# A change to a kernel

A Trainium2 kernel in Tile. Each change is traced through the code before it is run; then its result is given, and at the end why.

## The inputs

From the reference program:

~~~python
D_MODEL = 1024
BATCH = 1
SEQ = 128
DEPTH = 2
DEC_BATCH = 1
DEC_SEQ = 512
PAST_LEN = 128
GRID_W = 64
N_MOD = 9
D_FF = 2816
EPS = 1e-6
POOL_GROUPS = 4
POOL_GW = 64
POOL_W = POOL_GROUPS * POOL_GW
POOL_WINDOWS = (2, 4, 8, 16)
SGU_GROUPS = 4
SGU_GW = 64
SGU_W = SGU_GROUPS * SGU_GW
CHUNK = 128
MLA_HEADS = 8
QK_NOPE = 64
QK_ROPE = 32
V_HEAD = 64
Q_LORA = 256
KV_LORA = 128
MLA_W = MLA_HEADS * V_HEAD
ROPE_THETA = 10000.0
Q_BLOCK = 128
CONV_W = 256
CONV_K = 3
N_BRANCH = 4
IN_WIDTHS = (POOL_W, SGU_W, SGU_W, Q_LORA, KV_LORA, QK_ROPE, CONV_W, CONV_W, CONV_W)
IN_SPLITS = tuple(int(v) for v in np.cumsum(IN_WIDTHS)[:-1])
D_IN = int(sum(IN_WIDTHS))
kernel_name = 'hybrid_diffusion_parallel_mixer_step'
_drawn_inputs = setup_inputs
def setup_inputs(seed: int = 0) -> dict:
    key = jax.random.key(seed)
    ks = iter(jax.random.split(key, 40))
    def nrm(shape, scale):
        return jax.random.normal(next(ks), shape, jnp.float32) * scale
    def gain(shape):
        return 1.0 + nrm(shape, 0.02)
    D, L = D_MODEL, DEPTH
    return {
        'x_prompt': nrm((BATCH, SEQ, D), 1.0),
        'x_sample': nrm((DEC_BATCH, DEC_SEQ, D), 1.0),
        'cache_ckv': nrm((DEC_BATCH, DEPTH, PAST_LEN, KV_LORA), 1.0),
        'cache_krope': nrm((DEC_BATCH, DEPTH, PAST_LEN, QK_ROPE), 1.0),
        'c': nrm((DEC_BATCH, D), 1.0),
        'c_ctx': nrm((D,), 1.0),
        'w_mod': nrm((L, D, N_MOD * D), 0.5 * D ** -0.5),
        'b_mod': nrm((L, N_MOD * D), 0.01),
        'g_pre': gain((L, 3, D)),
        'g_post': gain((L, 3, D)),
        'w_ffn_gu': nrm((L, 2, D, 2 * D_FF), D ** -0.5),
        'w_ffn_dn': nrm((L, 2, D_FF, D), D_FF ** -0.5),
        'w_in': nrm((L, D, D_IN), D ** -0.5),
        'w_pool': nrm((L, POOL_GROUPS, POOL_GW, POOL_GW), POOL_GW ** -0.5),
        'pool_scale': gain((L, POOL_W)),
        'g_sgu': gain((L, SGU_W)),
        'w_sgu': nrm((L, SGU_GROUPS, CHUNK, CHUNK), CHUNK ** -0.5),
        'b_sgu': 1.0 + nrm((L, SGU_GROUPS, CHUNK), 0.01),
        'g_q': gain((L, Q_LORA)),
        'w_uq': nrm((L, Q_LORA, MLA_HEADS * (QK_NOPE + QK_ROPE)), Q_LORA ** -0.5),
        'g_kv': gain((L, KV_LORA)),
        'w_ukv': nrm((L, KV_LORA, MLA_HEADS * (QK_NOPE + V_HEAD)), KV_LORA ** -0.5),
        'conv_w': nrm((L, CONV_K, CONV_W), CONV_K ** -0.5),
        'w_br_pool': nrm((L, POOL_W, D), POOL_W ** -0.5),
        'w_br_sgu': nrm((L, SGU_W, D), SGU_W ** -0.5),
        'w_br_mla': nrm((L, MLA_W, D), MLA_W ** -0.5),
        'w_br_conv': nrm((L, CONV_W, D), CONV_W ** -0.5),
        'w_gate': nrm((L, D, N_BRANCH * D), D ** -0.5),
        'b_gate': nrm((L, N_BRANCH * D), 0.01),
        'w_o': nrm((L, D, D), D ** -0.5),
    }
def setup_inputs(seed=0):
    import zlib
    import numpy as np
    out = dict(_drawn_inputs(seed))
    spreads = {}
    factors = {'cache_ckv': 8.0,
     'cache_krope': 8.0,
     'b_mod': 2.977,
     'g_post': 5.329,
     'pool_scale': 8.0,
     'g_sgu': 8.0,
     'b_sgu': 8.0,
     'g_q': 8.0,
     'g_kv': 2.87,
     'b_gate': 8.0}
    for name, (base, spread) in spreads.items():
        noise = np.random.default_rng([zlib.crc32(name.encode()), seed]).standard_normal(out[name].shape)
        drawn = base * np.exp(spread * noise) if base else spread * noise
        out[name] = __import__('jax').numpy.asarray(drawn.astype(out[name].dtype))
    for name, factor in factors.items():
        out[name] = (out[name] * factor).astype(out[name].dtype)
    return out
~~~

## The kernel

This version passes the check below. Parts that the changes do not touch are left out, as marked.

~~~python
from contextlib import ExitStack
import numpy as np
import concourse.bass as bass
import concourse.tile as tile
from concourse import mybir
from concourse.masks import make_identity
F32 = mybir.dt.float32
F32R = mybir.dt.float32r
BF16 = mybir.dt.bfloat16
I32 = mybir.dt.int32
AF = mybir.ActivationFunctionType
ALU = mybir.AluOpType
AX = mybir.AxisListType
P = 128
DEPTH = 2
D = 1024
KC = 8
TP = 128
TS = 512
T = TP + TS
HW = T // 2
# ... lines 22 to 26 left out
HK = KC // 2 * P
# ... lines 28 to 31 left out
PADW = 672
PO, SO = 8, 152
PTW = 5 * 256
WN = max(4 * NK + 2 * 1152 + 2 * PTW + T, 6 * T + 7 * PADW, 8 * T + 2 * 1280)
# ... lines 36 to 45 left out
class Task:
    def __init__(self, name, fn, units=(), side=0, gen=(None, 0), ahead=2, flush=True):
        self.name, self.fn, self.units, self.side, self.gen, self.ahead = name, fn, units, side, gen, ahead
        self.flush = flush
class Piece:
    def __init__(self, kind, gate, up, env):
# ... lines 52 to 58 stand in the diff
        self.n = 0
    def nm(self, s):
        self.n += 1
        return f"{s}_{self.n}"
    def setup(self):
        tc, nc, ctx, a = self.tc, self.nc, self.ctx, self.a
        pool = lambda name, bufs, **kw: ctx.enter_context(tc.tile_pool(name=name, bufs=bufs, **kw))
# ... lines 66 to 91 left out
        self.d_sc = self.dram.tile([P, 2, D], F32, name="d_sc")
        self.d_x = self.dram.tile([P, KC, T], F32, name="d_x")
        self.d_f = self.dram.tile([KC, P, T], F32, name="d_f")
        self.d_acc = self.dram.tile([KC, P, T], F32, name="d_acc")
    def ps(self):
        return self.psum.tile([P, 2, 512], F32, tag="ps", name=self.nm("ps"))
    def t3(self):
        return self.tp.tile([P, HW], F32, tag="t3", name=self.nm("t3"), bufs=5)
    def t6(self):
        return self.tp.tile([P, T], F32, tag="t6", name=self.nm("t6"), bufs=4)
    def s6(self):
        return self.tp.tile([P, T], F32, tag="s6", name=self.nm("s6"), bufs=3)
    def slot(self, s, dt):
        return self.slots.tile([P, KC, T], dt, tag=s, name=self.nm("slot" + s))
    def unit_tile(self, small, w, dt, tag):
        if small:
            return self.sp.tile([P, 256], dt, tag="s" + tag, name=self.nm("s" + tag),
                                bufs=2 if tag == "raw" else 3)[:, :w]
        return self.wp.tile([P, 1024], dt, tag=tag, name=self.nm(tag))[:, :w]
    def advance(self, small, upto, later=None):
# ... lines 112 to 115 left out
        if small and self.sp is None:
            return
        while st["split"] < min(n, upto):
            self.fetch(small)
            r = st["raw"].pop(0)
            if isinstance(r, Piece):
                st["out"].append(self.make_piece(r))
                st["split"] += 1
# ... lines 124 to 126 left out
            lo = self.unit_tile(small, w, F32R, "wl")
            if later is None:
                self.split(h, lo, r)
            else:
                nc.scalar.copy(h, r)
                later.append(lambda h=h, lo=lo, r=r: nc.vector.tensor_sub(lo, r, h.bitcast(F32)))
            st["out"].append((h, lo))
            st["split"] += 1
    def fetch(self, small):
        st = self.streams[small]
        while st["dma"] < min(st["limit"], st["split"] + (2 if small else 3)):
            ap = st["plan"][st["dma"]]
            if isinstance(ap, Piece):
                if ap.kind == "b":
                    e = ap.env
                    e["g"] = self.unit_tile(False, 2 * HK, F32, "raw")
                    e["u"] = self.fp.tile([P, 2 * HK], F32, tag="ru", name=self.nm("ru"), bufs=2)
                    self.nc.sync.dma_start(e["g"], ap.gate)
                    self.nc.sync.dma_start(e["u"], ap.up)
# ... lines 146 to 149 left out
            self.nc.sync.dma_start(r, ap)
            st["raw"].append(r)
            st["dma"] += 1
    def make_piece(self, p):
        nc = self.nc
        e = p.env
# ... lines 156 to 178 stand in the diff
    def flush(self):
        later, self.later = self.later, []
        for f in later:
            f()
    def run(self, tasks):
        self.later = []
        small = lambda u: not isinstance(u, Piece) and u.shape[-1] <= 256
        self.streams = [dict(plan=[u for t in tasks for u in t.units if small(u) == k],
                             dma=0, split=0, get=0, raw=[], out=[]) for k in (False, True)]
# ... lines 188 to 191 left out
        for t in tasks:
            ws = []
            for u in t.units:
                st = self.streams[small(u)]
                st["get"] += 1
                self.advance(small(u), st["get"])
                ws.append(st["out"].pop(0))
            if t.units:
                for k in (True, False):
                    self.advance(k, self.streams[k]["get"] + t.ahead)
            if t.flush:
# ... lines 203 to 211 stand in the diff
        for k in range(n):
            (sh, sl), (mh, ml) = sts[k], mvs[k]
            nc.tensor.matmul(out, sh, mh, start=(k == 0), stop=False)
            nc.tensor.matmul(out, sh, ml, start=False, stop=False)
            nc.tensor.matmul(out, sl, mh, start=False, stop=(k == n - 1))
    def proj(self, ps, w, nk, mv, halves=(0, 1), k0=0, first=True, last=True):
        self.projs([(ps, w)], nk, mv, halves, k0, first, last)
    def projs(self, pw, nk, mv, halves, k0=0, first=True, last=True, hook=None):
        mh, ml = mv
        nc = self.nc
        for k in range(nk):
            if hook is not None:
                hook(k)
            ws = slice(k * P, (k + 1) * P)
            for ps, (wh, wl) in pw:
                for i, (st, m) in enumerate(((wh, mh), (wl, mh), (wh, ml))):
                    for hf in halves:
                        nc.tensor.matmul(ps[:, hf, :HW], st[:, ws], m[:, k0 + k, hf * HW:(hf + 1) * HW],
                                         start=(first and k == 0 and i == 0),
                                         stop=(last and k == nk - 1 and i == 2))
    def rsqrt(self, y, src, v, tmp, scale, v2=lambda t: t):
        nc = self.nc
        k = LN2 * 2.0 ** -23
        nc.scalar.activation(v2(v), src, AF.Identity, bias=self.eps[:], scale=scale)
        nc.scalar.activation(tmp, v.bitcast(I32), AF.Exp, bias=self.rsb[:, 1:2], scale=-k)
        nc.scalar.activation(y, v.bitcast(I32), AF.Exp, bias=self.rsb[:, 0:1], scale=-0.5 * k)
        yield
        nc.vector.scalar_tensor_tensor(tmp, tmp, -0.5, v, op0=ALU.mult, op1=ALU.mult)
        nc.vector.scalar_tensor_tensor(y, tmp, 1.5 + 1.67e-4, y, op0=ALU.add, op1=ALU.mult)
        nc.vector.scalar_tensor_tensor(tmp, y, -0.5, v, op0=ALU.mult, op1=ALU.mult)
        nc.vector.tensor_mul(tmp, tmp, y)
        nc.vector.scalar_tensor_tensor(y, tmp, 1.5, y, op0=ALU.add, op1=ALU.mult)
        yield
    def rms_steps(self, y, ssq, scale):
        nc = self.nc
        n = ssq.shape[-1]
        ps = self.ps()
        for i in range(n // HW):
            nc.tensor.matmul(ps[:, i, :HW], self.ones, ssq[:, i * HW:(i + 1) * HW], start=True, stop=True)
        if n == HW:
            return self.rsqrt(y, ps[:, 0, :HW], self.t3(), self.t3(), scale)
        return self.rsqrt(y, ps[:, :, :HW], self.t6(), self.t6(), scale,
                          lambda t: t.rearrange("p (a b) -> p a b", a=2))
    def rms_r(self, y, ssq, scale):
        for _ in self.rms_steps(y, ssq, scale):
            pass
    def cond_silu(self):
        self.sc = self.fp.tile([P, 2, D], F32, tag="sc", name=self.nm("sc"))
        self.nc.sync.dma_start(self.sc, self.d_sc)
    def mods(self, todo, bufs=2):
        nc, a = self.nc, self.a
        loads = []
        def load(i):
            if i < len(todo):
                l, s, c = todo[i]
                wm = self.fp.tile([P, D], F32, tag="wm", name=self.nm("wm"), bufs=bufs)
                nc.sync.dma_start(wm, a["w_mod"][l, s * KC + c])
                loads.append(wm)
        for i in range(bufs - 1):
            load(i)
        yield
        for i, (l, s, c) in enumerate(todo):
            load(i + bufs - 1)
# ... lines 275 to 281 stand in the diff
            if c == KC - 1:
                self.section_done(l, s)
            yield
    def section_done(self, l, s):
        nc = self.nc
        which, st = s % 3, s // 3
        m = self.mod[l][:, s * KC:(s + 1) * KC, :]
        if which == 1:
            g = self.par[l][:, C_GPRE + st * KC:C_GPRE + (st + 1) * KC]
            for j in range(2):
                nc.vector.scalar_tensor_tensor(self.co[l][:, st, :, j], m[:, :, j], 1.0, g,
                                               op0=ALU.add, op1=ALU.mult)
        elif which == 2:
            g = self.par[l][:, C_GPOST + st * KC:C_GPOST + (st + 1) * KC]
            for j in range(2):
                nc.vector.scalar_tensor_tensor(self.co[l][:, 3 + st, :, j], m[:, :, j],
                                               0.5 if st == 1 else 0.25, g,
                                               op0=ALU.mult, op1=ALU.mult)
    def segs(self, hf):
        return ((0, TP, 0), (TP, HW, 1)) if hf == 0 else ((HW, T, 1),)
    def chain(self, hf, ahead, kind, post=None, pre=None, out=None):
# ... lines 303 to 307 left out
        def scaled(src, c, r):
            if c >= KC:
                return None
            t = self.t3()
            nc.gpsimd.tensor_mul(t, src[:, c, s], r)
            return t
        def square(c, q):
            nc.scalar.activation(acc if c == 0 else q, self.x[:, c, s], AF.Square)
            if c:
                (nc.vector if ahead or c % 4 == 0 else nc.gpsimd).tensor_add(acc, acc, q)
        if post is not None:
# ... lines 319 to 321 left out
            self.rms_r(r1, self.ssq[:, s], 0.25 / D)
            solo = lambda c: pre is None and not ahead and c in (0, 3)
# ... lines 324 to 358 left out
        def first(c):
# ... lines 360 to 399 left out
    def evac_branch(self, ps, c, hf, prev):
# ... lines 401 to 407 left out
        def squares():
            if c == 0:
                nc.scalar.activation(ssq[:, s], f[:, c, s], AF.Square)
            else:
                q = self.t3()
# ... lines 413 to 415 left out
    def boundary(self, prev, cur, post, pre):
        tasks = []
        def begin():
            prev["tail_begin"]()
            self.ssq, self.acc, self.R = self.s6(), self.s6(), self.s6()
            self.hn = prev["hn"]() if prev["hn"] is not None else None
            for hf in (0, 1):
                self.gens[hf] = self.chain(hf, hf == fst, kind, post, pre, self.a["y"] if pre is None else None)
        def switch():
            prev["end"]()
            if pre is not None:
                self.h = self.hn
                cur["switch"]()
        def finish():
            for _ in self.gens[snd]:
                pass
            if cur is not None:
                cur["begin"]()
        kind = prev["kind"] + (cur["kind"] if cur is not None else "")
        fst, snd = (0, 1) if kind in ("MF", "F") else (1, 0)
        tasks.append(Task("b_begin", begin))
# ... lines 437 to 439 left out
        steps = STEPS["tail " + kind]
        for mk, n in zip(tail, steps):
            t = mk(snd)
            t.gen = (fst, n)
            tasks.append(t)
        tasks.append(Task("b_switch", switch, gen=(fst, 99)))
        if cur is None:
            tasks.append(Task("b_fin", finish))
            return tasks
        tasks.append(cur["pair"](fst, snd))
        steps = STEPS["head " + kind]
        for mk, n in zip(cur["head"][2:], steps):
            t = mk(fst)
            t.gen = (snd, n)
            tasks.append(t)
        tasks.append(Task("b_fin", finish))
        rest = [cur["pair"](snd, None)] + [mk(snd) for mk in cur["head"][2:]]
# ... lines 457 to 471 stand in the diff
            self.side = None
            if mod_todo:
                self.cond_silu()
                self.side = self.mods(mod_todo)
            S["act"] = None
        def spill():
            nc.gpsimd.dma_start(self.d_x, self.x)
            self.gens["sums"] = sums()
        def tail_begin():
            self.f = self.slot(self.fs, F32)
            self.x = self.slot(self.xs, F32)
            fst = slice(HW, T)
# ... lines 484 to 486 left out
            for c in range(KC):
                nc.gpsimd.dma_start(self.f[:, c, fst], self.d_f[c][:, fst])
            src = a["x"] if first else self.d_x
            nc.gpsimd.dma_start(self.x[:, :, fst], src[:, :, fst])
            for c in range(KC):
                nc.gpsimd.dma_start(self.f[:, c, snd], self.d_f[c][:, snd])
            nc.gpsimd.dma_start(self.x[:, :, snd], src[:, :, snd])
        def sums():
            sa, sb = (self.slots.tile([P, 4, KC // 2, HW], F32R, tag=t, name=self.nm("s")) for t in (self.xs, self.fs))
            S["S"] = [(sa[:, i], sb[:, i]) for i in range(4)]
            one, two = slice(0, HW), slice(HW, T)
            f = lambda t: t.bitcast(F32)
            dve = nc.vector
            for k in range(KC // 2):
                a1, a2, s31, s24 = (self.t6() for _ in range(4))
                for d, c in ((a1, k), (a2, KC // 2 + k)):
                    nc.gpsimd.tensor_add(d, f(self.h[0][:, c, :]), f(self.h[1][:, c, :]))
                dve.tensor_sub(s31[:, two], a1[:, two], a2[:, two])
                dve.tensor_sub(s31[:, one], a1[:, one], a1[:, two])
                dve.tensor_sub(s24[:, one], s31[:, two], a1[:, one])
                dve.tensor_add(s24[:, two], a2[:, one], s24[:, one])
                yield
                v = lambda t: t.rearrange("p (a b) -> p a b", a=2)
                for i, t in ((2, s24), (0, s31)):
# ... lines 511 to 517 stand in the diff
                more = isinstance(self.streams[False]["plan"][got], Piece)
                ahead = lambda n: self.advance(False, got + (n if more else max(1, n - 1)))
                xx, zy = self.ps(), self.ps()
                X, Z, Y = xx[:, 0, :HW], zy[:, 0, :HW], zy[:, 1, :HW]
                S3, S1, S2, S4 = S["S"]
                quarter = lambda r, k: [x[:, k * KC // 2:(k + 1) * KC // 2, r * HW:(r + 1) * HW] for x in self.h]
                def product(o, a, w, part, new):
                    n = KC // 2
                    for k in range(n):
                        ws = slice(part * HK + k * P, part * HK + (k + 1) * P)
# ... lines 528 to 568 stand in the diff
                    pass
            self.side = None
            self.ph.close()
        def gate_out(jj, ps, halves):
            t = S["t", jj, halves] = self.t6()
            for v, p in self.views(t, ps, halves):
                nc.scalar.activation(v, p, AF.Tanh, scale=0.5)
                nc.vector.scalar_tensor_tensor(v, v, 1.0, p, op0=ALU.add, op1=ALU.mult)
        def up_out(jj, ps, halves):
            t = S["t", jj, halves]
            for v, p in self.views(t, ps, halves):
                nc.vector.tensor_mul(v, v, p)
            s = slice(halves[0] * HW, (halves[-1] + 1) * HW)
            h, lo = (x[:, jj, s] for x in S["act"])
            self.later.append(lambda: self.split(h, lo, t[:, s]))
        def new_act(j):
            if S.get("part") != j:
# ... lines 586 to 605 stand in the diff
                p0, p1 = self.ps(), self.ps()
                self.projs([(p0, w0), (p1, w1)], KC, self.h, (hf,),
                           hook=lambda k: self.step(snd, snd is not None and k == KC // 2))
# ... lines 609 to 618 stand in the diff
            head.append(lambda hf, j=j: gate(j, j, (hf,)))
            head.append(lambda hf, j=j: up(j, j, (hf,)))
        mid = []
        if first:
            def first_fn(*ws):
                p = [self.ps() for _ in ws]
                self.projs(list(zip(p, ws)), KC, self.h, (0, 1), hook=self.first_hook)
                self.advance(False, 5)
                self.st.close()
                begin()
                self.gens["sums"] = sums()
                new_act(0)
                gate_out(0, p[0], (0, 1))
# ... lines 632 to 641 stand in the diff
                if j >= NJ - ntail:
                    tail.append(lambda hf, j=j, jj=jj: gate(j, jj, (hf,)))
                    tail.append(lambda hf, j=j, jj=jj: up(j, jj, (hf,)))
# ... lines 645 to 683 stand in the diff
        if len(halves) == 2:
            return [(t.rearrange("p (a b) -> p a b", a=2), ps[:, :, :HW])]
        hf = halves[0]
        return [(t[:, hf * HW:(hf + 1) * HW], ps[:, hf, :HW])]
    def mixer(self, l):
        a, nc = self.a, self.nc
        par = self.par[l]
        iu = {n: a["w_in"][l, i] for i, n in enumerate(IN_UNITS)}
        M = {}
        dve, act, pool = nc.vector, nc.scalar, nc.gpsimd
        two = lambda t: t.rearrange("p (a b) -> p a b", a=2)
        def switch():
            self.ph = ExitStack()
            M["p"] = self.ph.enter_context(self.tc.tile_pool(name=self.nm("mix"), bufs=1))
            self.sp = M["p"]
            self.streams[True]["limit"] = len(self.streams[True]["plan"]) * (l + 1) // DEPTH
            M["Z"] = M["p"].tile([P, WN], F32, tag="W", name=self.nm("Z"))
        def begin():
            pool.dma_start(self.d_x, self.x)
            sa = M["A"] = self.slots.tile([P, KC * T], F32, tag=self.xs, name=self.nm("sa"))
# ... lines 704 to 706 left out
            sb = self.slots.tile([P, KC * T], F32R, tag=self.fs, name=self.nm("sb"))
# ... lines 708 to 711 left out
            M["uc"] = M["p"].tile([P, TP], F32, tag="uc", name=self.nm("uc"))
            for b in (0, 3):
                M["br", b] = [M["p"].tile([P, 2, T], F32R, tag=f"br{b}{i}", name=self.nm("br")) for i in range(2)]
            M["ck"], M["kr"] = sa[:, 0:NK], sa[:, NK:2 * NK]
            self.gens["norms"] = norms()
            pool.dma_start(M["ck"][:, TP:TP + 128], a["c_ckv"][l])
            pool.dma_start(M["kr"][64:96, TP:TP + 128], a["c_kr"][l])
        def raw_out(name, o, ps, hf):
            s = slice(hf * HW, (hf + 1) * HW)
            Z = M["Z"]
            act.copy(Z[:, o + s.start:o + s.stop], ps[:, hf, :HW])
            sq = {"ckv": 0, "cq0": T, "cq1": T}.get(name)
            if sq is not None:
                d = Z[:, Z_SQ + sq + s.start:Z_SQ + sq + s.stop]
                if name == "cq1":
                    q = self.t3()
# ... lines 728 to 732 left out
            def fn(w):
                ps = self.ps()
                self.proj(ps, w, KC, self.h, (hf,))
                raw_out(name, o, ps, hf)
            return Task("in_" + name, fn, (iu[name],))
        def pair(hf, snd):
            def fn(w0, w1):
                p0, p1 = self.ps(), self.ps()
                self.projs([(p0, w0), (p1, w1)], KC, self.h, (hf,),
                           hook=lambda k: self.step(snd, snd is not None and k == KC // 2))
                raw_out("ckv", Z_KV, p0, hf)
                raw_out("kr", Z_KR, p1, hf)
# ... lines 745 to 756 left out
            def fn(w):
                ps = self.ps()
                self.proj(ps, w, KC, self.h, (hf,))
                x = zp_buf(cc)
                if hf == 1:
                    pads(x)
                for d, sl in padded(x, hf):
                    act.copy(x[:, d], ps[:, hf, sl])
# ... lines 765 to 769 left out
        def norms():
            Z, ck, kr = M["Z"], M["ck"], M["kr"]
# ... lines 772 to 794 left out
        def rope(dst, src, segs, eng=dve):
            t1, t2 = self.t6(), self.t6()
# ... lines 797 to 805 left out
        def windows(cc):
            x = zp_buf(cc)
            s1, s2, ic = (M["Z"][:, Z_T + i * PADW:Z_T + (i + 1) * PADW] for i in range(3))
            pool.dma_start(ic, a["icnt"][cc])
            pool.tensor_add(s1[:, 1:PADW], x[:, 0:PADW - 1], x[:, 1:PADW])
            if cc == 0:
                pool.tensor_add(s2[64:128, 2:PADW - 1], s1[64:128, 1:PADW - 2], s1[64:128, 3:PADW])
            else:
                pool.tensor_add(s2[:, 2:PADW - 1], s1[:, 1:PADW - 2], s1[:, 3:PADW])
                pool.tensor_add(s1[:, 4:PADW - 3], s2[:, 2:PADW - 5], s2[:, 6:PADW - 1])
                pool.tensor_add(s2[64:128, 8:PADW - 7], s1[64:128, 4:PADW - 11], s1[64:128, 12:PADW - 3])
            lo, hi = PO, PADW - PO
            pool.tensor_mul(ic[0:64, lo:hi], s1[0:64, lo:hi], ic[0:64, lo:hi])
            pool.tensor_mul(ic[64:128, lo:hi], s2[64:128, lo:hi], ic[64:128, lo:hi])
# ... lines 820 to 826 left out
        def pool_out(cc):
            def fn(w):
                ps = self.ps()
                d = [M["br", 0][i][:, cc:cc + 1, :] for i in range(2)]
                self.proj(ps, [x[:, cc * P:(cc + 1) * P] for x in w], 1, d)
                gain = par[:, C_PSC + cc:C_PSC + cc + 1]
                h, lo = (two(x[:, 0, :]) for x in d)
                act.activation(h, ps[:, :, :HW], AF.Identity, scale=gain)
                dve.scalar_tensor_tensor(lo, ps[:, :, :HW], gain, h.bitcast(F32), op0=ALU.mult, op1=ALU.subtract)
# ... lines 836 to 839 left out
            def fn(w):
                hs = (0, 1) if hf is None else (hf,)
                ps = self.ps()
                self.proj(ps, w, KC, self.h, hs)
                for k in hs:
                    for d, sl in padded(None, k):
                        act.copy(conv_buf(0)[:, d], ps[:, k, sl])
            return Task("in_zc", fn, (iu[f"zc{cc}"],), gen=("norms", n))
        def in_zx(cc, hf, n=0):
            def fn(w):
                hs = (0, 1) if hf is None else (hf,)
                ps = self.ps()
                self.proj(ps, w, KC, self.h, hs)
                z, x = conv_buf(0), conv_buf(1)
                if hf != 0:
                    pads(x)
                for k in hs:
                    for d, sl in padded(None, k):
                        dve.tensor_mul(x[:, d], z[:, d], ps[:, k, sl])
                if hf == 1:
                    return
                y = z
                lo, hi = PO, PADW - PO
                tap = lambda k: par[:, C_CONV + k * 2 + cc:C_CONV + k * 2 + cc + 1]
                dve.tensor_scalar_mul(y[:, lo:hi], x[:, lo - 1:hi - 1], tap(0))
                dve.scalar_tensor_tensor(y[:, lo:hi], x[:, lo:hi], tap(1), y[:, lo:hi],
                                         op0=ALU.mult, op1=ALU.add)
                dve.scalar_tensor_tensor(y[:, lo:hi], x[:, lo + 1:hi + 1], tap(2), y[:, lo:hi],
                                         op0=ALU.mult, op1=ALU.add)
# ... lines 869 to 879 left out
        def att_begin():
            W = M["p"].tile([P, WN], F32R, tag="W", name=self.nm("W"))
# ... lines 882 to 901 left out
        def gate(c, i):
            def fn(w):
                ps = self.ps()
                self.proj(ps, w, KC, self.h)
                G[c, i] = t = self.t6()
                act.activation(two(t), ps[:, :, :HW], AF.Tanh, scale=0.5,
                               bias=self.bg[:, l, i * KC + c:i * KC + c + 1])
            return Task("mgate", fn, (a["w_gate"][l, i, c],))
# ... lines 910 to 945 left out
            def fn(w):
                ps = self.ps()
                self.proj(ps, w, 2, M["cqn"])
                qf = self.t6()
                act.copy(two(qf)[0:64], ps[0:64, :, :HW])
                rope(qf, ps[:, :, :HW], ((0, 0, T),))
                self.split(M["q"][0], M["q"][1], qf[0:96])
            return Task("a_q", fn, (a["w_att"][l, hp][:, e * 256:(e + 1) * 256],))
        def a_k(hp):
            def fn(w):
                wh, wl = w
                ps = self.ps()
                for hf in range(2):
                    s = slice(hf * NK // 2, (hf + 1) * NK // 2)
                    self.mm3(ps[:, hf, :NK // 2], [(wh, wl)], [(M["ckvT"][0][:, s], M["ckvT"][1][:, s])])
                for e in range(2):
                    src = ps[64 * e:64 * e + 64, :, :NK // 2]
                    khv, klv = (two(x)[0:64] for x in M["kt"][e])
                    act.copy(khv, src)
                    dve.tensor_sub(klv, src, khv.bitcast(F32))
            return Task("a_k", fn, (a["w_att"][l, hp][:, 512:640],))
        def a_v(hp):
            def fn(w):
                wh, wl = w
                for tl0, n in ((0, 4), (4, 2)):
                    ps = self.ps()
                    pv = ps.rearrange("p a (b c) -> p (a b) c", c=256)
                    for i in range(n):
                        s = slice((tl0 + i) * P, (tl0 + i + 1) * P)
                        self.mm3(pv[:, i, :P], [(M["ckvT"][0][:, s], M["ckvT"][1][:, s])], [(wh, wl)])
                    for e in range(2):
                        vh, vl = (x[:, tl0:tl0 + n, 128 * e:128 * e + 64] for x in M["v"])
                        src = pv[:, 0:n, 64 * e:64 * e + 64]
                        act.copy(vh, src)
                        dve.tensor_sub(vl, src, vh.bitcast(F32))
# ... lines 981 to 996 left out
        def a_score(hp, e, part):
            def fn():
                qh, ql = M["q"]
                kh, kl = M["kt"][e]
                pt = pts(part)
                todo = []
                for qi in range(2):
                    ps = self.ps()
                    b = TP + (2 * part + qi) * P
                    qs = slice(b, b + P)
                    for hf in range(2):
                        s = slice(TP + hf * HW, TP + (hf + 1) * HW)
                        self.mm3(ps[:, hf, :HW], [(qh[:, qs], ql[:, qs])], [(kh[:, s], kl[:, s])])
                    todo.append((pt[qi], ps[:, :, :HW]))
                if part == 0:
                    ps = self.ps()
                    self.mm3(ps[:, 0, :TP], [(qh[:, :TP], ql[:, :TP])], [(kh[:, :TP], kl[:, :TP])])
                    todo.append((pt[2], ps[:, 0, :TP]))
                softmax(todo)
            return Task("a_score", fn)
        def a_tr(hp, e, part):
            def fn():
                pt = pts(part)
                pth, ptl = M["PT"]
                for j0, n in ((0, 3), (3, 2)):
                    ps = self.ps()
                    pv = ps.rearrange("p a b -> p (a b)")
                    for j in range(j0, j0 + n):
                        for qi in range(2):
                            o = (j - j0) * 256 + qi * P
                            nc.tensor.transpose(pv[:, o:o + P], pt[qi][:, j * P:(j + 1) * P], self.ident)
                    w = n * 256
                    outs = [(pth[:, j0 * 256:j0 * 256 + w], ptl[:, j0 * 256:j0 * 256 + w], pv[:, :w])]
                    if j0 and part == 0:
                        nc.tensor.transpose(pv[:, w:w + P], pt[2], self.ident)
                        outs.append((*M["PC"], pv[:, w:w + P]))
                    for h, lo, src in outs:
                        act.copy(h, src)
                    for h, lo, src in outs:
                        dve.tensor_sub(lo, src, h.bitcast(F32))
            return Task("a_tr", fn)
        def a_pv(hp, e, part):
            def fn():
                pth, ptl = M["PT"]
                vh, vl = M["v"]
                vs = slice(64 * e, 64 * e + P)
                ps = self.ps()
                self.mm3(ps[:, 0, :256], [(vh[:, j + 1, vs], vl[:, j + 1, vs]) for j in range(5)],
                         [(pth[:, j * 256:(j + 1) * 256], ptl[:, j * 256:(j + 1) * 256]) for j in range(5)])
                rows = slice(64 * e, 64 * e + 64)
                b = TP + part * 256
                if part == 0:
                    self.mm3(ps[:, 1, :P], [(vh[:, 0, vs], vl[:, 0, vs])],
                             [M["PC"]])
                act.copy(M["att"][rows, hp, b:b + 256], ps[rows, 0, :256])
                if part == 0:
                    act.copy(M["att"][rows, hp, 0:TP], ps[rows, 1, :P])
            return Task("a_pv", fn)
        fill = []
# ... lines 1056 to 1062 stand in the diff
        steps = [(hp, e, part) for hp in range(4) for e in range(2) for part in range(2)]
        mid += [a_k(0), a_q(0, 0), Task("in_u", lambda w: in_u(w, 0), (iu["u0"],)), a_v(0), fill.pop(0)]
        mid.append(a_score(*steps[0]))
        for n, (hp, e, part) in enumerate(steps):
            f = fill[2 * n:2 * n + 2]
            mid += f[:1]
            mid.append(a_tr(hp, e, part))
            nxt = steps[n + 1] if n + 1 < len(steps) else None
            if nxt:
                keys = nxt[2] == 1 and nxt[1] == 1 and nxt[0] < 3
                mid.append(a_score(*nxt))
            mid += f[1:] if nxt else [Task("in_u", lambda w: in_u(w, 1), (iu["u1"],))]
            if nxt and keys:
                mid.append(a_k(nxt[0] + 1))
            mid.append(a_pv(hp, e, part))
            if nxt and nxt[2] == 1 and n + 2 < len(steps):
                mid.append(a_q(*steps[n + 2][:2]))
            if e == 1 and part == 1 and hp < 3:
                mid.append(a_v(hp + 1))
# ... lines 1082 to 1086 left out
        def in_u(w, cc):
            ps = self.ps()
            self.proj(ps, w, KC, self.h)
            if cc:
                act.copy(two(u_parts(1)[0][1]), ps[:, :, :HW])
                return
            c, s = (p[1] for p in u_parts(0))
            act.copy(c, ps[:, 0, :TP])
            act.copy(s[:, 0:HW - TP], ps[:, 0, TP:HW])
            act.copy(s[:, HW - TP:], ps[:, 1, :HW])
        def att_end():
            W = M["p"].tile([P, WN], F32R, tag="W", name=self.nm("W"))
# ... lines 1099 to 1101 left out
            for i in range(4):
                self.split(M["br", 2][0][:, i, :], M["br", 2][1][:, i, :], M["att"][:, i, :])
        def in_v(w0, w1):
# ... lines 1105 to 1121 left out
            for i in range(5):
                s, r = slice(i * 256, (i + 1) * 256), st[:, 1, i:i + 1]
                h, lo = (x[:, s] for x in M["vn"])
# ... lines 1125 to 1179 left out
            def fn(w):
                ps = self.ps()
                self.proj(ps, w, KC, M["mh"], (hf,))
                self.evac_branch(ps, c, hf, False)
# ... lines 1184 to 1190 left out
    def build(self):
# ... lines 1192 to 1195 left out
        self.side = None
        def start():
            self.st = ExitStack()
            sp = self.st.enter_context(self.tc.tile_pool(name="st", bufs=1))
# ... lines 1200 to 1250 left out
            def dot(s, c, j):
                junk = sp.tile([P, D], BF16, tag="junk", name=self.nm("junk"), bufs=1)
# ... lines 1253 to 1264 left out
            def squares():
                sums = (acc, self.s6())
                for c in range(KC):
                    q = sums[c] if c < 2 else self.t6()
                    nc.scalar.activation(q, self.x[:, c, :], AF.Square)
                    if c > 1:
                        nc.vector.tensor_add(sums[c % 2], sums[c % 2], q)
                nc.vector.tensor_add(acc, *sums)
            def hi(c):
                h = hs[c] = self.t6()
                nc.gpsimd.tensor_mul(h, self.x[:, c, :], r)
                for b, e, cd in ((0, TP, 0), (TP, T, 1)):
                    nc.scalar.activation(h[:, b:e], h[:, b:e], AF.Identity, bias=mod[:, c, cd:cd + 1],
                                         scale=co[:, 0, c, cd:cd + 1])
                nc.scalar.copy(self.h[0][:, c, :], h)
            def lo(c):
                nc.vector.tensor_sub(self.h[1][:, c, :], hs.pop(c), self.h[0][:, c, :].bitcast(F32))
            squares()
            silu()
            rs = self.rms_steps(r, acc, 1.0 / D)
            next(rs)
# ... lines 1286 to 1288 left out
            next(rs)
            def hook(k):
# ... lines 1291 to 1300 left out
                if 0 <= k + 1 < KC:
                    lo(k + 1)
                if k == KC - 1:
                    nc.sync.dma_start(self.d_sc, sc)
            hook(-3)
            hook(-2)
            for f in subs:
                f()
# ... lines 1309 to 1316 stand in the diff
        for l in range(DEPTH):
            for st in range(3):
                if st == 1:
                    m = self.mixer(l)
                    cur = dict(kind="M", head=m["head"], pair=m["pair"], mid=m["mid"], tail=m["tail"],
                               switch=m["switch"], begin=m["begin"],
                               tail_begin=m["tail_begin"], end=m["end"], between=m["between"], hn=lambda m=m: m["M"]["mh"])
                else:
# ... lines 1325 to 1331 stand in the diff
                prev, pl = cur, (l, st)
        tasks += self.boundary(prev, None, pl, None)
        self.run(tasks)
def body(tc, a):
    with ExitStack() as ctx:
        with tc.manual_schedule():
# ... lines 1338 to 1354 left out
def _icnt_table():
    t = np.zeros((2, P, PADW), np.float32)
    for g, w in enumerate((2, 4, 8, 16)):
# ... lines 1358 to 1442 left out
~~~

## The check

Each version is built for the chip and then run in the instruction-level simulator with its race detector on. The run must end, and the outputs must be finite and agree with the reference within bounds. A version can fail by a data race, a semaphore race, a deadlock, NaN or inf, wrong values, a read of memory that it has not written, or a refusal by the build. The simulator fills memory that was never written with NaN and refuses most reads of bytes that still belong to an earlier tile. Tile gives a tile its slot at its first write; tiles of one tag take their slots in the order in which the code first writes them, while other ready work may be reordered; a deadlock over slots is found when the kernel is built.

## Change 1, to the kernel above

~~~diff
--- before.py
+++ after.py
@@ -52,7 +52,7 @@
         self.kind, self.gate, self.up, self.env = kind, gate, up, env
 def pieces(gate, up):
     env = {}
-    return tuple(Piece(k, gate, up, env) for k in ("b", "2", "u", "g"))
+    return tuple(Piece(k, gate, up, env) for k in ("b", "t", "u", "4"))
 class Kernel:
     def __init__(self, tc, ctx, a):
         self.tc, self.nc, self.ctx, self.a = tc, tc.nc, ctx, a
@@ -156,23 +156,28 @@
         g, u = e["g"], e["u"]
         one, two = slice(0, HK), slice(HK, 2 * HK)
         add = nc.gpsimd.tensor_add
-        if p.kind == "2":
+        if p.kind == "4":
             h, lo = (self.fp.tile([P, HK], F32R, tag=t, name=self.nm(t)) for t in ("wh2", "wl2"))
-            self.split(h, lo, e["t2"])
+            self.split(h, lo, g[:, two])
             return h, lo
+        if p.kind == "b":
+            t = e["t"] = self.fp.tile([P, 2 * HK], F32, tag="wt", name=self.nm("wt"))
+            add(t[:, one], g[:, one], u[:, one])
+            add(t[:, two], t[:, one], u[:, two])
+            add(u[:, one], u[:, one], u[:, two])
         h = self.unit_tile(False, 2 * HK, F32R, "wh")
         lo = self.unit_tile(False, 2 * HK, F32R, "wl")
-        self.split(h, lo, u if p.kind == "u" else g)
+        self.split(h, lo, {"b": g, "t": e["t"], "u": u}[p.kind])
         if p.kind == "b":
-            t2 = e["t2"] = self.fp.tile([P, HK], F32, tag="wt", name=self.nm("wt"))
-            add(g[:, one], g[:, one], u[:, one])
-            add(t2, g[:, one], u[:, two])
-            add(u[:, one], u[:, one], u[:, two])
-            add(g[:, two], g[:, two], t2)
+            add(g[:, two], g[:, two], e["t"][:, two])
         return h, lo
     def split(self, h, lo, src):
         self.nc.scalar.copy(h, src)
         self.nc.vector.tensor_sub(lo, src, h.bitcast(F32))
+    def mod_steps(self, n):
+        for _ in range(n):
+            if self.side is not None:
+                next(self.side, None)
     def step(self, name=None, k=0):
         for _ in range(k):
             next(self.gens[name], None)
@@ -203,9 +208,7 @@
                 self.flush()
             self.step(*t.gen)
             t.fn(*ws)
-            for _ in range(t.side):
-                if self.side is not None:
-                    next(self.side, None)
+            self.mod_steps(t.side)
     def mm3(self, out, sts, mvs):
         nc = self.nc
         n = len(sts)
@@ -275,7 +278,7 @@
             wm = loads.pop(0)
             ch = s * KC + c
             for j in range(2):
-                junk = self.fp.tile([P, D], BF16, tag="junk", name=self.nm("junk"), bufs=1)
+                junk = self.t6().bitcast(BF16)[:, :D]
                 nc.vector.tensor_tensor_reduce(
                     junk, wm, self.sc[:, j, :], 0.5, self.par[l][:, C_BMOD + ch:C_BMOD + ch + 1],
                     ALU.mult, ALU.add, self.mod[l][:, ch, j:j + 1])
@@ -457,15 +460,15 @@
         for i, t in enumerate(rest):
             tasks.append(t)
             if i in cur["between"]:
-                n, more = cur["between"][i]
-                t.gen = ("norms", n)
+                name, n, more = cur["between"][i]
+                t.gen = (name, n)
                 tasks += more
         return tasks
     def ffn(self, l, st, mod_todo, first=False):
         a, nc = self.a, self.nc
         wg = a["w_gu"][2 * l + st // 2]
         wd = a["w_dn"][2 * l + st // 2]
-        S = {}
+        S, sides = {}, {}
         def begin():
             self.ph = ExitStack()
             self.fp = self.ph.enter_context(self.tc.tile_pool(name=self.nm("ffn"), bufs=1))
@@ -511,7 +514,7 @@
                     self.split(sa[:, i:i + 2, k, :], sb[:, i:i + 2, k, :], v(t))
                 yield
         def block(j, jj):
-            def fn(wb, w2, wu, wg2):
+            def fn(wb, wt, wu, w4):
                 if jj == 0:
                     new_act(j)
                 got = self.streams[False]["get"]
@@ -528,41 +531,41 @@
                         for i, (x, y) in enumerate(((0, 0), (1, 0), (0, 1))):
                             nc.tensor.matmul(o, w[x][:, ws], a[y][:, k, :], start=(new and k == 0 and i == 0),
                                              stop=(k == n - 1 and i == 2), skip_group_check=not new)
-                t, u = self.t6(), self.t6()
+                t, u = self.t6(), self.t3()
                 one, two = slice(0, HW), slice(HW, T)
-                k1, k2, k5 = self.t3(), self.t3(), self.t3()
+                k2, k5 = self.t3(), self.t3()
                 product(X, quarter(0, 0), wb, 0, True)
-                nc.scalar.copy(k1, X)
+                nc.scalar.copy(Z, X)
                 self.flush()
-                product(Z, quarter(0, 1), wb, 1, True)
-                nc.vector.tensor_add(t[:, one], k1, Z)
+                product(Y, S1, wt, 0, True)
+                nc.scalar.copy(k5, Y)
+                product(X, S2, wt, 1, False)
+                nc.scalar.copy(k2, X)
+                product(Z, quarter(0, 1), wb, 1, False)
                 ahead(1)
-                if self.side is not None:
-                    next(self.side, None)
-                product(X, S2, w2, 0, False)
-                nc.scalar.copy(k2, X)
                 e1, e2 = self.t3(), self.t3()
-                nc.scalar.activation(e1, t[:, one], AF.Tanh, scale=0.5)
-                nc.vector.scalar_tensor_tensor(t[:, one], e1, 1.0, t[:, one], op0=ALU.add, op1=ALU.mult)
-                product(Y, S1, wg2, 0, True)
-                nc.scalar.copy(k5, Y)
+                nc.scalar.activation(e1, Z, AF.Tanh, scale=0.5)
+                nc.vector.scalar_tensor_tensor(t[:, one], e1, 1.0, Z, op0=ALU.add, op1=ALU.mult)
                 product(X, S3, wu, 0, False)
-                nc.vector.tensor_sub(u[:, two], k5, X)
+                nc.vector.tensor_sub(u, k5, X)
                 ahead(2)
+                self.mod_steps(sides[j])
                 product(Y, S4, wu, 1, False)
-                nc.vector.tensor_sub(u[:, one], Y, k2)
-                nc.vector.tensor_mul(t[:, one], t[:, one], u[:, one])
+                nc.vector.tensor_sub(Y, Y, k2)
+                nc.vector.tensor_mul(t[:, one], t[:, one], Y)
                 ahead(3)
-                product(X, quarter(1, 1), wg2, 1, False)
+                product(X, quarter(1, 1), w4, 0, False)
                 nc.scalar.activation(e2, X, AF.Tanh, scale=0.5)
                 nc.vector.scalar_tensor_tensor(t[:, two], e2, 1.0, X, op0=ALU.add, op1=ALU.mult)
-                nc.vector.tensor_mul(t[:, two], t[:, two], u[:, two])
+                nc.vector.tensor_mul(t[:, two], t[:, two], u)
                 h, lo = (x[:, jj, :] for x in S["act"])
                 self.later.append(lambda: self.split(h, lo, t))
                 if not more:
                     self.flush()
                 ahead(4)
-            return Task("block", fn, pieces(wg[j, 0], wg[j, 1]), ahead=0, flush=False)
+            t = Task("block", fn, pieces(wg[j, 0], wg[j, 1]), ahead=0, flush=False)
+            t.j = j
+            return t
         def end():
             if self.side is not None:
                 for _ in self.side:
@@ -586,20 +589,20 @@
                 S["part"] = j
                 S["act"] = [self.fp.tile([P, max(PARTS), T], F32R, tag=f"act{i}", name=self.nm("act"))
                             for i in range(2)]
-        def gate(j, jj, halves, side=0):
+        def gate(j, jj, halves):
             def fn(w):
                 if jj == 0:
                     new_act(j)
                 ps = self.ps()
                 self.proj(ps, w, KC, self.h, halves)
                 gate_out(jj, ps, halves)
-            return Task("gate", fn, (wg[j, 0],), side)
-        def up(j, jj, halves, side=0):
+            return Task("gate", fn, (wg[j, 0],))
+        def up(j, jj, halves):
             def fn(w):
                 ps = self.ps()
                 self.proj(ps, w, KC, self.h, halves)
                 up_out(jj, ps, halves)
-            return Task("up", fn, (wg[j, 1],), side)
+            return Task("up", fn, (wg[j, 1],))
         def pair(hf, snd):
             def fn(w0, w1):
                 new_act(0)
@@ -609,10 +612,6 @@
                 gate_out(0, p0, (hf,))
                 up_out(0, p1, (hf,))
             return Task("pair", fn, (wg[0, 0], wg[0, 1]), ahead=1)
-        def load_f(c):
-            if c < KC:
-                t = S["f", c] = self.s6()
-                nc.sync.dma_start(t, self.d_f[c])
         nhead = 0 if first else NHEAD
         head = []
         for j in range(nhead):
@@ -632,10 +631,10 @@
                 up_out(0, p[1], (0, 1))
                 gate_out(1, p[2], (0, 1))
             mid.append(Task("first", first_fn, (wg[0, 0], wg[0, 1], wg[1, 0]), ahead=0))
-            mid.append(up(1, 1, (0, 1), 1))
+            mid.append(up(1, 1, (0, 1)))
         tail = []
         ntail = 2
-        j0 = 0
+        j0 = before = 0
         for part, nj in enumerate(PARTS):
             for jj in range(nj):
                 j = j0 + jj
@@ -645,39 +644,42 @@
                 elif part:
                     mid.append(block(j, jj))
                 elif j >= (2 if first else nhead):
-                    mid.append(gate(j, jj, (0, 1), 1))
-                    mid.append(up(j, jj, (0, 1), 1))
+                    mid.append(gate(j, jj, (0, 1)))
+                    mid.append(up(j, jj, (0, 1)))
+                    if first:
+                        mid[-1].gen = mid[-2].gen = ("sums", 1)
             if part == len(PARTS) - 1:
                 break
             for c in range(KC):
                 def dn(w, c=c, part=part, nj=nj):
                     ps = self.ps()
-                    if part and c == 0:
-                        load_f(0)
-                        load_f(1)
                     self.proj(ps, w, nj, S["act"])
+                    t = self.s6()
+                    nc.scalar.copy(t.rearrange("p (a b) -> p a b", a=2), ps[:, :, :HW])
                     if part == 0:
-                        t = self.s6()
+                        nc.gpsimd.dma_start(self.d_f[c], t)
                     else:
-                        t = S.pop(("f", c))
-                    tv = t.rearrange("p (a b) -> p a b", a=2)
-                    if part == 0:
-                        nc.scalar.copy(tv, ps[:, :, :HW])
-                    else:
-                        nc.vector.tensor_add(tv, tv, ps[:, :, :HW])
-                        load_f(c + 2)
-                    nc.gpsimd.dma_start(self.d_f[c], t)
-                mid.append(Task("down", dn, (wd[c][:, j0 * P:(j0 + nj) * P],), 1, gen=("sums", int(part == 0))))
+                        nc.gpsimd.dma_start(self.d_f[c], t, accum_op=ALU.add)
+                mid.append(Task("down", dn, (wd[c][:, j0 * P:(j0 + nj) * P],), gen=("sums", int(part == 0))))
             j0 += nj
+            before = before or len(mid)
         def dn2(c, hf):
             def fn(w):
                 ps = self.ps()
                 self.proj(ps, w, PARTS[-1], S["act"], (hf,))
                 self.evac_branch(ps, c, hf, True)
             return Task("down2", fn, (wd[c][:, j0 * P:NJ * P],))
-        for t in mid:
-            if t.name in ("gate", "up"):
-                t.side += 1
+        room = {"gate": 1.4, "up": 1.4, "down": 1.0, "block": 1.0}
+        rooms = [room.get(t.name, 0.0) * (0.5 if t.name == "down" and i < before else 1.0) for i, t in enumerate(mid)]
+        done, n = 0.0, 0
+        for t, x in zip(mid, rooms):
+            done += x
+            k = int(len(mod_todo) * done / sum(rooms) + 0.5) - n
+            n += k
+            if t.name == "block":
+                sides[t.j] = k
+            else:
+                t.side = k
         tail += [lambda hf, c=c: dn2(c, hf) for c in range(KC)]
         return head, pair, mid, tail, begin, end, spill, tail_begin
     def views(self, t, ps, halves):
@@ -1056,7 +1058,8 @@
         for c in range(KC):
             for i in (0, 3):
                 fill += [gate(c, i), branch(c, i)]
-        between = {3: (1, []), 4: (1, [Task("windows", lambda: windows(0))]), 5: (1, []), 6: (1, [])}
+        between = {3: ("norms", 1, []), 4: ("norms", 1, [Task("windows", lambda: windows(0))]),
+                   5: ("norms", 1, []), 6: ("norms", 1, [])}
         mid = [conv_out(0, 2), in_zc(1, None, 1), Task("pooling", lambda: pooling(0)), in_zx(1, None, 1),
                Task("windows", lambda: windows(1)), pool_out(0), conv_out(1, 1), Task("pooling", lambda: pooling(1)),
                fill.pop(0), pool_out(1), Task("att_begin", att_begin)]
@@ -1309,8 +1312,8 @@
             hook(-1)
             self.first_hook = hook
         sec = lambda l, r: [(l, s, c) for s in r for c in range(KC)]
-        todo = {(0, 0): sec(0, range(2, 8)), (0, 2): sec(0, (8,)) + sec(1, range(0, 5)), (1, 0): sec(1, range(5, 9)),
-                (1, 2): []}
+        todo = {(0, 0): sec(0, range(2, 8)), (0, 2): sec(0, (8,)) + sec(1, range(0, 3)), (1, 0): sec(1, range(3, 8)),
+                (1, 2): sec(1, (8,))}
         nop = lambda: None
         tasks = [Task("start", start)]
         prev = None
@@ -1325,7 +1328,7 @@
                     head, pair, mid, tail, begin, end, spill, back = self.ffn(l, st, todo[l, st], prev is None)
                     cur = dict(kind="F", head=head, pair=pair, mid=mid, tail=tail,
                                switch=begin, begin=spill, tail_begin=back, end=end,
-                               between={}, hn=None)
+                               between={i: ("sums", 1, []) for i in range(3, 9)}, hn=None)
                 if prev is not None:
                     tasks += self.boundary(prev, cur, pl, (l, st))
                 tasks += cur["mid"]
~~~

### Trace

1. The diff in order.
 - Pieces: kinds become b, t, u, 4.
 - `make_piece`: "wt" grows from [P,512] to [P,1024] F32 (+2048 bytes); "b" does its first three adds before the split and the add into `g[:, two]` after it; "4" splits `g[:, two]`.
 - `mod_steps(n)` replaces inline `next(self.side)`.
 - `mods`: junk moves from ffn tag "junk" (2048 bytes) to tag "t6", bufs 4.
 - `boundary`: `between` entries become triples.
 - `block`: product order changes; Z and Y in PSUM are written by ScalarE and VectorE; `u` is a `t3`.
 - `gate`/`up`/`load_f`: side arguments and the reload of d_f go.
 - Gates and ups of the first ffn step "sums".
 - `dn`: copies to `s6`, and for part > 0 uses `accum_op=ALU.add` into `d_f`.
 - Side steps are spread by `rooms`.
 - `todo`: section 8 of layer 1 moves from (1,0) to (1,2).
 - The ffn `between` becomes indices 3 to 8.

2. Weights. New "b" gives t = [g1+u1, g1+u1+u2], u = [u1+u2, u2], wb = [g1, g2], then g2 += t2. Old "g" was [g1+u1, g2+g1+u1+u2] and old "2" was g1+u1+u2. So wt part 0 is old wg2 part 0, wt part 1 is old w2, and w4 is old wg2 part 1. The dict reads `e["t"]`, which "b" sets before "t" or "u" is made. `add(u[:, one], ...)` follows `add(t[:, one], ...)`, so t1 sees the original u1. This closes.

3. Space in the ffn pool: wt +2048, junk −2048, net 0. Phase (1,2) now allocates sc and wm, as (1,0) already does with the same tags. This closes.

4. Weight slots. At `ahead(1)` both wb and wt are consumed; at `ahead(2)` the next "t" is made with wt long read; at `ahead(3)` both parts of wu are read; at `ahead(4)` w4 is read, so the single wh2 slot is free. The single wt slot is rewritten at the next "b", after the split of "t" and after the add that reads t2. No cycle.

5. Block algebra. X = g1·q(0,0), copied into Z, then Z += g2·q(0,1): the first gate half. Y = (g1+u1)·S1 goes to k5. X += wt1·S2 goes to k2. X += wu0·S3, and u = k5−X. Y += wu1·S4, then Y−k2. X += w4·q(1,1). Each equals its old counterpart. Does Y−k2 read two PSUM inputs? k2 is a `t3` in SBUF, so there is one. Live `t3` tiles: u, k2, k5, e1, e2 are five, against bufs=5.

6. `nc.scalar.copy(Z, X)` followed by `product(Z, quarter(0, 1), wb, 1, False)`: does the matmul add or overwrite? The Trainium skill (PSUM page) states that ScalarE writes leave the written-bits alone, and that a matmul without the first flag adds only where the bit is set. Each `ps()` tile is two banks, and PSUM has 8, so at most four slots exist. Blocks with part > 0 follow eight "down" tasks, each writing `ps[:, 0:2, :HW]` with start, so columns 0..319 have their bits set in both banks of every slot. Blocks afterwards start only on X and Y over those same 320 columns, and Z never clears its bits. The add happens. X, Z and Y sit in three distinct banks. This closes by the eight downs.

7. "t6" slots. A sums step holds a1, a2, s31, s24: all four. Is another t6 live then? In the first ffn, up(1) does not step sums. gate(2) flushes and then runs the first half (four tiles). Then `gate_out` takes the slot of a1 or a2, whose last reads are in that half. up(2) runs the second half, the splits, and then `up_out`. gate(3) flushes before its step, so up(2)'s t is free. Gates always meet the four-tile half and ups the split half. In `rest`, index 0 is the pair, 1 gate, 2 up, 3 gate, so index 3 is again a gate. Between halves, junk has one spare slot beside s24, s31 and t. In a block, t of the previous block is flushed before `mod_steps`. Junk is 640 F32 = 1280 BF16, cut to 1024: in bounds. No deadlock.

8. `gens["sums"]` is set in `spill`, which `finish` calls before `rest`. In the first ffn, `first_fn` sets it. The downs of part 0 still give eight steps, so sums is complete before the first block.

9. `accum_op` from `nc.gpsimd`: the Trainium skill (DMA page) allows accumulate only on SWDGE and requires waiting for the earlier DMA. Both touch the tracked tile `d_f[c]`, and Tile orders them. The dtype is F32 on both sides. This closes.

10. Mod steps. The loop computes `k = int(len(mod_todo) * done / sum(rooms) + 0.5) - n`, so the total over `mid` is exactly len(mod_todo). What does that many `next` calls do? `mods` first runs `load(0)` and reaches a bare `yield`. Call 1 computes nothing, call 2 computes item 0, and call N computes item N−2. After N calls, item N−1 is open. Only `end()` (`for _ in self.side: pass`) runs it, together with its `section_done`.

11. Which section is left to `end()` in each phase?
 - (0,0), 48 items: last is section 7 of layer 0, needed before (0,2). Harmless.
 - (0,2), 32 items: last is layer 1 section 2, the post gain of (1,0). The boundary needs only 8 of layer 0 and 0, 1 of layer 1. Harmless.
 - (1,0), 40 items: last is section 7; the boundary needs 2, 3, 4. Harmless.
 - (1,2), 8 items: section 8, c = 0..7. Eight calls compute c = 0..6. Item c=7 and `section_done(1, 8)`, the only printed writer of `co[1][:, 5, :, :]`, wait for `end()`.

12. When is `co[1][:, 5]` needed? The last boundary has post=(1,2), pre=None, out=y. After `b_begin`, the tail tasks step `gens[fst]` (kind "F", fst=0). Then comes `Task("b_switch", switch, gen=(fst, 99))`. `run` does `self.step(*t.gen)` before `t.fn(*ws)`, so 99 `next` calls finish the first half's chain before `switch()` calls `prev["end"]()`. Tail tasks have side 0 and `begin` in `ffn` does not prime the generator, so no ninth call comes earlier. Lines 324 to 358 and 484 to 486 are left out, but a chain that is finished by then must already have applied the post gain of (1,2) to half 0 of y.

13. Does another writer exist? Section 8 of layer 1 was formerly computed in (1,0), and the new `todo` removes it there. `start` handles work before section 2 of layer 0. So the gains read for half 0 are bytes never written, filled with NaN. Tile orders accesses by the order written, so the late write comes after the read and does not help. Nor is this a race: the later write is simply ordered behind the reader.

14. Weighing. The block, slots and accumulate DMA close. The fault in steps 10 to 13 is independent of schedule: the last section is one generator step short and its post gain is read before `section_done`. As the co tile is partly written and is not another tile's memory, a refusal of the access is less likely than the NaN fill travelling into y. The forecast is NaN, with an unwritten-read report as the next candidate.

Verdict before the run: it produces NaN or inf (chance of passing: 9 in 100).

### Result

The version read memory that it had not written, or went out of bounds.

~~~text
RuntimeError: Attempt to read data for sbuf tensor co1_93 (id: 15) accessed memory that's uninitialized
~~~

## Trying a fix

Steps 10 to 13 found this. `co1_93` in the message is the layer 1 gain tile, whose part `[:, 5]` only `section_done(1, 8)` writes. The repair can supply the missing ninth `next` before the last boundary. Running `mods` to its bare `yield` at creation does this for every phase.

~~~diff
--- before.py
+++ after.py
@@ -477,4 +477,5 @@
                 self.cond_silu()
                 self.side = self.mods(mod_todo)
+                self.mod_steps(1)
             S["act"] = None
         def spill():
~~~

The priming call issues only the first `wm` load, so the len(mod_todo) steps in `mid` compute every item and its `section_done`, including section 8 of layer 1 before the last boundary. The load goes into the pool just opened, behind `sc` on the same queue, and `wm` keeps two slots. Each junk tile comes one call earlier, still after its task, so the four `t6` slots suffice. The remaining risk is a second fault hidden by this one, in the block order or the accumulating stores. Chance of passing: 84 in 100.

The patched version passed the check.

The pass confirms the priming call as a cure: the last item and its `section_done` now run within `mid`. It was not run on a chip. No order beyond need is added and no part of the change is given up. "still after its task" is false for blocks, which call `self.mod_steps(sides[j])` inside `fn`. "only `section_done(1, 8)` writes" holds for the printed lines, and the slice `[:, 5]` rested on the left-out chain.

## Why change 1 failed

The rule that decides the case comes from the code: the first `next` on a generator that begins with a bare `yield` computes nothing, so N items need N+1 calls, and a read placed before the last one in program order gets no help from Tile. The old `todo` protected these lines: section 8 was computed in (1,0), whose `end()` came long before. A chip would be harmed too: by the code's order, half 0 of `y` would be scaled by leftover bytes (not run).

The trace in hindsight. Steps 10 to 13 decided it, and the recount agrees with them. The cause was reached, but the form of the report was misjudged.

Step 14 is false in "a refusal of the access is less likely than the NaN fill travelling into y": the message shows the read of `co1` itself refused as uninitialized.

Step 12 rested on left-out lines of the chain. The message confirms an unwritten read of `co1`, though not its slice. The patched version keeps the accumulating DMA, the `copy(Z, X)` seed and the t6 junk and passes, so nothing in the check speaks against steps 6, 7 and 9.

To carry over. When side work done by a generator is redistributed to exactly as many calls as items, count the calls that reach only a priming `yield`. Then check that the last item is finished before its first reader, above all when a section moves to a later phase.
